# A change to a kernel

A Trainium2 kernel in raw Bass. Each change is traced through the code before it is run; then its result is given, and at the end why.

## The inputs

From the reference program:

~~~python
D_MODEL = 2048
BATCH = 1
SEQ = 256
DEPTH = 1
MEM_LEN = 256
EPS = 1e-6
NEG_INF = -1e30
ROPE_THETA = 500000.0
Q_BLOCK = 128
DA_HEADS = 8
DA_DK = 64
DA_DV = 2 * DA_DK
NSA_HEADS = 16
NSA_GROUPS = 4
NSA_HPG = NSA_HEADS // NSA_GROUPS
NSA_DK = 64
CMP_LEN = 32
CMP_STRIDE = 16
CMP_HIDDEN = 128
SEL_LEN = 64
SEL_TOPK = 16
WINDOW = 512
FORCE_BONUS = 100.0
ROPE_DIM = DA_DK // 4
X_HEADS = 4
X_DH = 128
PEER_HEADS = 8
PEER_NKEYS = 128
PEER_EXPERTS = PEER_NKEYS * PEER_NKEYS
PEER_DQ = 256
PEER_TOPK = 16
PEER_CHUNK = 128
SPLIT_SIZES = (DA_HEADS * 2 * DA_DK, DA_HEADS * 2 * DA_DK, DA_HEADS * DA_DV,
               NSA_HEADS * NSA_DK, 6 * NSA_GROUPS * NSA_DK, NSA_HEADS * 3, 2 * D_MODEL)
IN_COLS = sum(SPLIT_SIZES)
SPLIT_POINTS = [int(o) for o in np.cumsum(SPLIT_SIZES)[:-1]]
kernel_name = 'hybrid_diffattn_nsa_peer_block'
~~~

The reference program's inputs, by name, type and shape:

~~~text
x: float32 [1, 256, 2048]
mem: float32 [1, 256, 2048]
positions: int32 [1, 256]
norm_mix_g: float32 [1, 2048]
w_in: float32 [1, 2048, 9776]
da_lambda_q1: float32 [1, 64]
da_lambda_k1: float32 [1, 64]
da_lambda_q2: float32 [1, 64]
da_lambda_k2: float32 [1, 64]
da_subln_g: float32 [1, 128]
nsa_cmp_pos: float32 [1, 32, 64]
nsa_cmpk_w1: float32 [1, 2048, 128]
nsa_cmpk_w2: float32 [1, 128, 64]
nsa_cmpv_w1: float32 [1, 2048, 128]
nsa_cmpv_w2: float32 [1, 128, 64]
w_branch_da: float32 [1, 1024, 2048]
w_branch_nsa: float32 [1, 1024, 2048]
w_out: float32 [1, 2048, 2048]
norm_x_g: float32 [1, 2048]
norm_mem_g: float32 [1, 2048]
w_xq: float32 [1, 2048, 512]
w_xkv: float32 [1, 2048, 1024]
w_xo: float32 [1, 512, 2048]
norm_ffn_g: float32 [1, 2048]
peer_wq: float32 [1, 2048, 2048]
peer_keys1: float32 [1, 128, 128]
peer_keys2: float32 [1, 128, 128]
peer_u: float32 [1, 16384, 2048]
peer_v: float32 [1, 16384, 2048]
norm_final_g: float32 [2048]
~~~

## The kernel

This version passes the check below. Parts that the changes do not touch are left out, as marked.

~~~python
import math
from contextlib import ExitStack
import numpy as np
import concourse.bass as bass
from concourse import mybir
F32 = mybir.dt.float32
U32 = mybir.dt.uint32
I32 = mybir.dt.int32
F32R = mybir.dt.float32r
ALU = mybir.AluOpType
ACT = mybir.ActivationFunctionType
AX = mybir.AxisListType
P = 128
D = 2048
S = 256
C = S // P
KT = D // P
NW = 512
# ... lines 19 to 26 left out
N_H, N_G, N_DK = 16, 4, 64
ZQ, ZK, ZV, NQ, NKV = 0, 1024, 2048, 3072, 4096
QKV_COLS = NKV + 6 * N_G * N_DK
NG_COLS = N_H * 3
BG = QKV_COLS + NG_COLS
K_CMP, V_CMP, K_SEL, V_SEL, K_WIN, V_WIN = (NKV + 256 * n for n in range(6))
ATT_SCALE = DA_DK ** -0.5
LAMBDA_INIT = 0.8 - 0.6 * math.exp(-0.3 * 0)
# ... lines 35 to 40 stand in the diff
PH, PK, NKEYS = 8, 16, 128
UNITS = PH * C
# ... lines 43 to 57 left out
T_CMP = T_QKV + K_CMP // NW
# ... lines 59 to 87 left out
        self.eng, self.sem, self.n, self.var, self.per = eng, sem, 0, None, 0
# ... lines 89 to 98 left out
def block_program(nc, x, mem, positions, norm_mix_g, w_in, lq1, lk1, lq2, lk2, subln_g, cmp_pos, ck1, ck2,
                  cv1, cv2, w_bda, w_bnsa, w_out, norm_x_g, norm_mem_g, w_xq, w_xkv, w_xo, norm_ffn_g,
                  peer_wq, keys1, keys2, peer_u, peer_v, norm_final_g, out):
    ctx = ExitStack()
    with ctx:
        def sb(name, shape, dt=F32):
            return ctx.enter_context(nc.sbuf_tensor(name, shape, dt))
        def sem(name):
            return ctx.enter_context(nc.semaphore(name))
# ... lines 108 to 120 left out
        xr = at_kb("xr", 48, [P, 2, KT, S], F32R)
# ... lines 122 to 124 left out
        orr = at_kb("orr", RES_KB, [P, 2, KT, S], F32R)
        xr2 = at_kb("xr2", 80 + 32, [P, 2, KT, S], F32R)
# ... lines 127 to 131 left out
        z = big[:, 0:C * QKV_COLS].rearrange("p (c n) -> p c n", c=C)
        gates_flat = big[:, C * QKV_COLS:]
# ... lines 134 to 139 stand in the diff
        xg = [big[:, 2048:4096], big[:, 9088:11136]]
        gmem, gmix, square_a = (big[:, n * D:(n + 1) * D] for n in (1, 2, 3))
# ... lines 142 to 151 left out
        arena = att[:, :]
        rot = arena[:, 0:1024].rearrange("p (k n) -> p k n", k=4)
        twice = arena[:, 3968:6016].rearrange("p (t c g h d) -> p t c g h d", t=2, c=C, g=N_G, h=2)
        rot_b = arena[:, 6016:6144].rearrange("p (k n) -> p k n", k=4)
        xsT = arena[:, 0:2048].rearrange("p (t g s) -> p t g s", t=2, g=N_G)
        blk = arena[:, 2048:2048 + 2 * 960].rearrange("p (t l g n) -> p t l g n", t=2, l=CMP_LEN // 2, g=N_G)
        dT = arena[:, 0:512].rearrange("p (t s) -> p t s", t=2)
        nqT = arena[:, 512:1024].rearrange("p (t s) -> p t s", t=2)
        kT = arena[:, 1024:1280]
        Sc, Pr, at = ([m[:, f:f + 1024].rearrange("p (b n) -> p b n", b=2) for m in (arena, later)] for f in (1536, 2560, 3584))
# ... lines 162 to 168 stand in the diff
        ox = later[:, 4608:5632].rearrange("p (c n) -> p c n", c=C)
        raw_pieces = [wq[:, s, :, :] for s in range(8)] + [later[:, f:f + KS * NW].rearrange("p (k n) -> p k n", k=KS) for f in (2048, 3072, 5120)] + [wb[:, s, :, :] for s in range(8)] + [product_t[:, f:f + KS * NW].rearrange("p (k n) -> p k n", k=KS) for f in (0, KS * NW)]
# ... lines 171 to 174 left out
        kxT = sb("kxT", [P, X_H, S])
# ... lines 176 to 178 left out
        cm_add = sb("cm_add", [P, C, N_CMP])
        cm_mul = sb("cm_mul", [P, C, N_CMP])
# ... lines 181 to 190 stand in the diff
        rope = sb("rope", [P, 6, C, ROPE_HALF])
        inv = sb("inv", [P, ROPE_HALF])
# ... lines 193 to 204 left out
        coef = sb("coef", [P, 4])
        tmp3 = sb("tmp3", [P, 3 * N_DK])
# ... lines 207 to 213 stand in the diff
        kxT_flat = kxT[:, :, :].rearrange("p h s -> p (h s)")
        wk = vmem_flat[:, 0:256].rearrange("p (t n) -> p t n", t=2)
# ... lines 216 to 237 left out
        psum = ctx.enter_context(nc.psum_tensor("banks", [P, 8 * NW], F32))
        B = [psum[:, n * NW:(n + 1) * NW] for n in range(8)]
        V_BANKS = (B[4:8], B[0:4])
        vacc = psum[:, 4 * NW:8 * NW]
# ... lines 242 to 261 left out
        cmp_staged, blk_ready, hid_ready, hid_done, cmp_ready, cmp_done = map(sem, ("cmp_staged", "blk_ready", "hid_ready", "hid_done", "cmp_ready", "cmp_done"))
        staged, sc_ready, sc_free, nm_ready, exp_done = map(sem, ("staged", "sc_ready", "sc_free", "nm_ready", "exp_done"))
# ... lines 264 to 269 stand in the diff
        pool_turns, pe_turns, dve_turns = map(sem, ("pool_turns", "pe_turns", "dve_turns"))
# ... lines 271 to 287 left out
                eng.wait_ge(u_landed[r], UNITS * 64 + 16 * turn)
# ... lines 289 to 295 stand in the diff
            return m.rearrange("(s k p) n -> s p k n", k=KS, p=P)
# ... lines 297 to 300 left out
        def _(sp):
            def mem_quarter(q):
                cols = slice(q * NW, (q + 1) * NW)
# ... lines 304 to 306 left out
            def x_quarter(q):
                cols = slice(q * NW, (q + 1) * NW)
# ... lines 309 to 324 left out
            with sp.Fori(0, T_CMP + 1 - T_QKV) as i:
                for n in range(PIECES):
                    load(n, i + T_QKV, wi[n][:, :, bass.ds(i * NW, NW)])
# ... lines 328 to 330 left out
            for n in range(PIECES):
                load(n, first + T_QKV, wi[n][:, :, first * NW:(first + 1) * NW])
                m, ls = (ck1, cv1)[n // HP], slice(n % HP * 4, n % HP * 4 + 4)
                sp.dma_start(w1[:, n // HP, ls, :], m[0].rearrange("(l p) h -> p l h", p=P)[:, ls, :]).then_inc(w1_landed, 16)
            with sp.Fori(T_CMP + 2 - T_QKV, N_QKV) as i:
                for n in range(PIECES):
                    load(n, i + T_QKV, wi[n][:, :, bass.ds(i * NW, NW)])
            for n in range(PIECES):
                load(n, T_NG, wi[n][:, :, QKV_COLS:BG], NG_COLS)
            with sp.Fori(0, N_BG) as i:
                for n in range(PIECES):
                    load(n, i + T_BG, wi[n][:, :, bass.ds(i * NW + BG, NW)])
            br = (pieces_of(w_bda[0]), pieces_of(w_bnsa[0]))
            with sp.Fori(0, N_BR) as i:
                for n in range(PIECES):
                    load(n, i + T_BR, br[n // 4][n % 4][:, :, bass.ds(i * NW, NW)])
# ... lines 347 to 353 left out
            with sp.Fori(1, N_WO) as i:
                for n in range(PIECES):
                    load(n, i + T_WO, wo[n][:, :, bass.ds(i * NW, NW)])
# ... lines 357 to 409 left out
        def _(pool):
# ... lines 411 to 419 left out
            link(nc.gpsimd.memset(cm_mul[:, :, :], 1.0))
            for m, fill in ((cm_add, NEG), (cm_mul, 0.0)):
                nc.gpsimd.affine_select(out=m[:, :, :], in_=m[:, :, :], compare_op=ALU.is_ge, fill=fill,
                                        base=-(CMP_LEN - 1), pattern=[[P, C], [-CMP_STRIDE, N_CMP]],
                                        channel_multiplier=1).then_inc(consts_ready, 1)
            nc.gpsimd.iota(iota16[:, :], pattern=[[1, PK]], base=0, channel_multiplier=0,
# ... lines 426 to 432 stand in the diff
                      (pos_i[:, 0:1], positions[0, 0:P].rearrange("(p o) -> p o", o=1)),
                      (pos_i[:, 1:2], positions[0, P:S].rearrange("(p o) -> p o", o=1))]
            assert len(smalls) == N_SMALL
# ... lines 436 to 446 left out
            for t, base in enumerate((K_CMP, V_CMP)):
                for c in range(C):
# ... lines 449 to 454 stand in the diff
                for j in range(2):
                    pool.wait_ge(dT_ready, g * 2 + j)
                    pool.sem_inc(pool_turns, 1)
                    nc.gpsimd.tensor_copy(dqk[:, :, 0, :], z[:, :, bass.ds(g * 256 + (ZQ + 128 * j), 128)])
                    nc.gpsimd.tensor_copy(dqk[:, :, 1, :], z[:, :, bass.ds(g * 256 + (ZK + 128 * j), 128)]).then_inc(staged, 1)
                    if j == 0:
                        pool.wait_ge(kT_ready, g)
                        pool.sem_inc(pool_turns, 1)
                        nc.gpsimd.tensor_copy(kks[:, :, 0, :], z[:, :, bass.ds(g * 64 + K_SEL, 64)])
                        nc.gpsimd.tensor_copy(kks[:, :, 1, :], z[:, :, bass.ds(g * 64 + K_WIN, 64)]).then_inc(staged, 1)
                    pool.wait_ge(nqT_ready, g * 2 + j)
                    pool.sem_inc(pool_turns, 1)
                    for k in range(2):
                        last = nc.gpsimd.tensor_copy(nqs[:, :, :, k, :], z[:, :, bass.ds(g * 256 + (NQ + 128 * j), 128)].rearrange("p c (t d) -> p c t d", t=2))
# ... lines 469 to 474 left out
            def fetch_u(u, j, par):
# ... lines 476 to 479 left out
                nc.gpsimd.indirect_dma_start(u_ring[:, r, :], None, peer_u[0],
                                             bass.IndirectOffsetOnAxis(ap=idx_u[par][:, j:j + 1], axis=0)).then_inc(u_landed[r], 16)
            def fetch_v(u, j, par):
# ... lines 483 to 486 left out
                nc.gpsimd.indirect_dma_start(v_ring[:, r, :], None, peer_v[0],
                                             bass.IndirectOffsetOnAxis(ap=idx_v[par][:, j:j + 1], axis=0)).then_inc(v_landed[r], 16)
# ... lines 489 to 493 left out
            def fetch_last(j):
# ... lines 495 to 501 left out
                nc.gpsimd.indirect_dma_start(last_slot(j), None, peer_v[0],
                                             bass.IndirectOffsetOnAxis(ap=idx_v[1][:, j:j + 1], axis=0)
# ... lines 504 to 518 left out
            def step(u, par, more=True):
# ... lines 520 to 574 left out
        def _(pe):
# ... lines 576 to 580 left out
            def transpose_all(bank, tiles):
                for src, col in tiles:
                    p, m = src.shape
                    last = nc.tensor.transpose(bank[0:m, col:col + p], src, ident[0:p, 0:p])
                return last
# ... lines 586 to 632 left out
            pe.wait_ge(small_landed, 16 * N_SMALL)
            transposes(G_POS, [(raw[0:CMP_LEN, 1, :], 0)])
# ... lines 635 to 645 left out
            pe.wait_ge(cmp_staged, 1)
            for t in range(2):
                for c in range(C):
                    transposes(G_CMP + 2 * t + c, [(twice[:, t, c, g, :, :].rearrange("p h d -> p (h d)"), g * P) for g in range(N_G)])
            for tile in range(T_CMP + 2, T_NG):
                whole(tile, xr)
            for n in range(PIECES):
# ... lines 653 to 655 left out
                for k in range(KS):
                    kk = n * KS + k
                    w_h, w_l = (ws[:, n % WR, t, k, 0:NG_COLS] for t in range(2))
                    dst = B[0][0:NG_COLS, 0:S]
# ... lines 660 to 666 left out
            for t in range(2):
                pe.wait_ge(blk_ready, t + 1)
                for l in range(CMP_LEN // 2):
                    last = nc.tensor.matmul(B[5 + t][:, 0:60], w1[:, t, l, :], blk[:, t, l, :, :].rearrange("p g n -> p (g n)"),
                                            start=(l == 0), stop=(l == CMP_LEN // 2 - 1))
                last.then_inc(hid_ready, 1)
            pe.wait_ge(act_steps, 3)
# ... lines 674 to 683 stand in the diff
            def score(U, u, pairs):
                pe.wait_ge(sc_free, U + 1)
# ... lines 686 to 695 left out
            def values(U, products, evs=None):
                pe.wait_ge(at_ready, U + 2)
                pe.wait_ge(ev_done, (U if evs is None else evs) + 1)
                pe.sem_inc(pe_turns, 1)
                for dst, terms in products:
                    for n, (a, v) in enumerate(terms):
                        last = nc.tensor.matmul(dst, a, v, start=(n == 0), stop=(n == len(terms) - 1))
                last.then_inc(pv_ready, 1)
            with pe.Fori(0, N_G) as g:
                for j in range(2):
                    step = g * 2 + j
                    U = [g * 12 + (6 * j + u) for u in range(6)]
                    def fill(n):
                        part(step + T_BG, step + T_BG, n, xr)
                    def S_(u):
                        c = u % 2
                        nk = (c + 1) * P
                        if u < 2:
                            score(U[u], u, [(dT[64 * m:64 * m + 64, 0, c * P:(c + 1) * P], dT[64 * m:64 * m + 64, 1, 0:nk]) for m in range(2)])
                        else:
                            score(U[u], u, [(nqT[64 * m:64 * m + 64, u // 2 - 1, c * P:(c + 1) * P], kT[64 * m:64 * m + 64, 0:nk]) for m in range(2)])
                    def TP(u):
                        c = u % 2
                        if u < 2:
                            probs_T(U[u], u, c + 1, da_ready, step * 2 + (c + 1))
                        else:
                            probs_T(U[u], u, 2 * (c + 1), exp_done, U[u] + 1 + LAG)
                    def PV(u):
                        c = u % 2
                        a = at[0][:, u % 2, :]
                        kcs = range(c + 1)
                        if u < 2:
                            values(U[u], [(B[7][:, 0:P], [(a[:, kc * P:(kc + 1) * P], z[:, kc, bass.ds(g * 256 + (ZV + 128 * j), 128)]) for kc in kcs])])
# ... lines 729 to 738 stand in the diff
                    transpose_all(B[4], [(dqk[:, c, t, :], (2 * t + c) * P) for t in range(2) for c in range(C)]).then_inc(dT_ready, 1)
# ... lines 740 to 748 left out
                    pe.wait_ge(dT_free, step + 1)
# ... lines 750 to 752 left out
                    S_(0)
                    pe.wait_ge(nqT_free, step + 1)
# ... lines 755 to 771 stand in the diff
                    fill(4)
# ... lines 773 to 779 stand in the diff
                    fill(5)
                    PV(3), TP(4)
                    fill(6)
                    PV(4), TP(5)
# ... lines 784 to 1078 left out
        def _(act):
            A = nc.scalar.activation
# ... lines 1081 to 1085 left out
            def squares(count, dst, src, junk):
                if count:
                    act.wait_ge(sq_done, count)
                A(junk, src, ACT.Square, accum_out=dst).then_inc(sq_done, 1)
# ... lines 1090 to 1092 left out
            def hi(n, tile, cols=NW):
# ... lines 1094 to 1096 left out
                A(ws[:, q % WR, 0, :, 0:cols], wraw[:, q % WR, :, 0:cols], ACT.Copy).then_inc(w_hi, 1)
# ... lines 1098 to 1101 left out
            A(warm[:, :], ident[:, 0:1], ACT.Square)
            def evac_hi(n, number, dst):
                act.wait_ge(tp_ready[n % 2], n // 2 + 1)
                A(dst, four(n), ACT.Copy).then_inc(hi_done, 1)
# ... lines 1106 to 1115 left out
            def copy_acc(c, tile, acc, dst, norm):
                acc_wait(c, tile, acc)
                act.wait_ge(rstd_done, norm_count(norm, c))
                A(dst, B[c], ACT.Copy, scale=rstd[:, 2 * norm + c:2 * norm + c + 1]).then_inc(acc_free[c], 1)
            def evac(n, dst, src):
                act.wait_ge(tp_ready[n % 2], n // 2 + 1)
                A(dst, src, ACT.Copy).then_inc(tp_free[n % 2], 1)
# ... lines 1123 to 1153 left out
            A(rope[:, 4, :, :], rope[:, 2, :, :], ACT.Sin)
            A(rope[:, 5, :, :], rope[:, 3, :, :], ACT.Sin).then_inc(sin_done, 1)
            def qkv_tile(i):
                for n in range(PIECES):
                    hi(n, i + T_QKV)
                for c in range(C):
                    copy_acc(c, i + T_QKV, i + T_QKV, z[:, c, bass.ds(i * NW, NW)], 1)
# ... lines 1161 to 1173 left out
            acc_wait(1, T_NG, T_NG)
            A(gnT[:, :], B[0][0:NG_COLS, 0:S], ACT.Copy).then_inc(acc_free[0], 1)
# ... lines 1176 to 1191 stand in the diff
                act.wait_ge(nm_ready, U + 1)
                act.wait_ge(pt_ready, U + 1)
                for m in range(2):
                    last = A(Pr[x][:, u % 2, m * nk:(m + 1) * nk], Sc[x][:, u % 2, m * nk:(m + 1) * nk], ACT.Exp,
                             bias=nmx[:, u % 2, m:m + 1], accum_out=sums[:, u, 1 + m:2 + m])
                last.then_inc(exp_done, 1)
            def x_exps(v):
                act.wait_ge(nm_ready, 48 + v + 1)
                act.wait_ge(pt_ready, 48 + v + 1)
                for m in range(2):
                    last = A(Pr[1][:, v % 2, m * S:(m + 1) * S], B[X_BANKS[v]][:, m * S:(m + 1) * S], ACT.Exp,
                             scale=X_SCALE, bias=x_nmx[:, v, m:m + 1], accum_out=sums[:, v, 1 + m:2 + m])
                last.then_inc(exp_done, 1)
            def copy_pt(U, u, nt, x=0):
                act.wait_ge(pt_ready, U + 1 + LAG)
                act.wait_ge(pv_ready, U + 1)
                A(at[x][:, u % 2, 0:nt * P], B[6][:, 0:nt * P], ACT.Copy).then_inc(at_ready, 1)
            with act.Fori(0, N_G) as g:
                for j in range(2):
                    step = g * 2 + j
                    U = [g * 12 + (6 * j + u) for u in range(6)]
                    act.wait_ge(sc_ready, U[0] + LAG)
                    act.wait_ge(dT_ready, step + 1)
                    A(dT, B[4].rearrange("p (t s) -> p t s", t=2), ACT.Copy).then_inc(dT_free, 1)
                    if j == 0:
                        act.wait_ge(kT_ready, g + 1)
                        A(kT, B[5][:, 0:S], ACT.Copy).then_inc(kT_free, 1)
                    act.wait_ge(nqT_ready, step + 1)
                    A(nqT, B[2].rearrange("p (t s) -> p t s", t=2), ACT.Copy).then_inc(nqT_free, 1)
                    nt = [1, 2, 2, 4, 2, 4]
                    nks = [P, 2 * P] * 3
                    tile = step + T_BG
# ... lines 1224 to 1226 left out
                    copy_pt(U[0], 0, nt[0])
                    hi(1, tile)
# ... lines 1229 to 1241 stand in the diff
                    exps(U[5], 5, nks[5])
                    copy_pt(U[4], 4, nt[4])
# ... lines 1244 to 1247 left out
                    for c in range(C):
                        acc_wait(c, step + T_BG, step + T_BG)
                        A(gates[:, c, bass.ds(g * 1024 + 512 * j, NW)], B[c], ACT.Tanh, scale=rhalf[:, c:c + 1]).then_inc(acc_free[c], 1)
            def mix_hi(i):
                for c in range(C):
                    act.wait_ge(tp_ready[c], i + (G_MIX // 2 + 1))
                    A(xr[:, 0, bass.ds(i * 4, 4), c * P:(c + 1) * P], four(c), ACT.Copy).then_inc(hi_done, 1)
# ... lines 1255 to 1267 left out
            def x2_hi(i):
                for c in range(C):
                    act.wait_ge(tp_ready[c], i + (G_X2 // 2 + 1))
                    A(xr2[:, 0, bass.ds(i * 4, 4), c * P:(c + 1) * P], four(c), ACT.Copy).then_inc(hi_done, 1)
# ... lines 1272 to 1301 left out
            def h_square(q, c):
                act.wait_ge(h_done, 2 * N_WO + 4 * c + q + 1)
                A(stage_b[:, c, :], h[:, c, q * NW:(q + 1) * NW], ACT.Square, accum_out=h_ssq[:, c, q:q + 1]).then_inc(h_sq, 1)
# ... lines 1305 to 1320 left out
            def query_tile(i):
                for c in range(C):
# ... lines 1323 to 1326 left out
                    A(stage_b[:, c, :], B[c], ACT.Copy, scale=rstd[:, 6 + c:7 + c]).then_inc(acc_free[c], 1)
                    act.wait_ge(acc_free[c], i + (A_PQ + 2))
                    act.sem_inc(act_steps, 1)
                for c in range(C):
                    act.wait_ge(tp_ready[c], i * 2 + (GQ // 2 + 1))
                    A(qpT[:, :, c * P:(c + 1) * P], four(c), ACT.Copy).then_inc(tp_free[c], 1)
                for hh in range(2):
                    act.wait_ge(tp_ready[hh], i * 2 + (GQ // 2 + 2))
                    A(scores[:, bass.ds(i * 1024 + 512 * hh, 512)] if not isinstance(i, int) else scores[:, i * 1024 + 512 * hh:i * 1024 + 512 * hh + 512],
                      B[2 + hh], ACT.Copy).then_inc(tp_free[hh], 1)
            def route_softmax(u):
                act.wait_ge(route_scores, u + 1)
                A(ex[:, :], sc16[:, :], ACT.Exp, bias=nsc[:, :], accum_out=exs[:, 0:1]).then_inc(route_exp, 1)
            def h0_query(c):
# ... lines 1341 to 1345 left out
                A(stage_b[:, c, 0:HW], B[c][:, 0:HW], ACT.Copy, scale=rstd[:, 6 + c:7 + c]).then_inc(act_steps, 1)
# ... lines 1347 to 1359 left out
            A(x_at[1], B[6], ACT.Copy).then_inc(at_ready, 1)
# ... lines 1361 to 1373 left out
            for c in range(C):
                A(stage_b[:, c, HW:2 * HW], B[4 + c][:, 0:HW], ACT.Copy, scale=rstd[:, 6 + c:7 + c]).then_inc(acc_free[c], 1)
# ... lines 1376 to 1382 left out
            def gelu(par, u):
                act.wait_ge(dot_done, u * 16 + (16 + RING))
                A(act_u[:, :], dots[:, par, :], ACT.Gelu, scale=rstd[:, 6 + par:7 + par]).then_inc(gelu_done, 1)
            def diagonals(par, u, js):
                for j in js:
                    act.wait_ge(v_used, u * 16 + (j + 1))
                    A(diag[:, j % RING, :], ident[:, :], ACT.Copy, scale=ga[:, par, j:j + 1]).then_inc(diag_ready, 1)
# ... lines 1390 to 1413 left out
            def last_diagonals(ps):
                for p in ps:
                    act.wait_ge(v_used, (UNITS - 1) * 16 + (p + 1))
                    A(diag[:, p % RING, :], ident[:, :], ACT.Copy, scale=ga[:, 1, 2 * p:2 * p + 1]).then_inc(diag_ready, 1)
# ... lines 1418 to 1421 left out
            for q in range(4):
                act.wait_ge(h_last, q + 1)
                A(product[:, q * NW:(q + 1) * NW], h[:, 1, q * NW:(q + 1) * NW], ACT.Square, accum_out=last_ssq[:, q:q + 1]).then_inc(last_sq, 1)
            act.wait_ge(pre_done, 2)
            act.wait_ge(last_rstd, 1)
            for q in range(2):
                cols = slice(q * NW, (q + 1) * NW)
                A(xn3[:, 1, cols], xn3[:, 1, cols], ACT.Copy, scale=rstd[:, 10:11]).then_inc(y_act, 1)
        @block.vector
        def _(dve):
# ... lines 1432 to 1463 left out
            def lo(n, tile, cols=NW):
                q = n + AHEAD
                dve.wait_ge(w_hi, tile * PIECES + (q + 1))
                V.tensor_tensor(ws[:, q % WR, 1, :, 0:cols], wraw[:, q % WR, :, 0:cols], ws[:, q % WR, 0, :, 0:cols].bitcast(F32),
                                ALU.subtract).then_inc(w_split, 1)
            def next_cols(n, cols, following):
                return cols if n + AHEAD < PIECES else following
            def evac_lo(n, number, pair):
                dve.wait_ge(hi_done, number + 1)
                V.tensor_tensor(pair[1], B[2 + n % 2].rearrange("p (t s) -> p t s", t=4), pair[0].bitcast(F32),
                                ALU.subtract).then_inc(tp_free[n % 2], 1)
# ... lines 1475 to 1505 left out
            V.tensor_copy(posT[:, :], B[2][:, 0:CMP_LEN]).then_inc(tp_free[0], 1)
# ... lines 1507 to 1514 left out
            dve.wait_ge(small_landed, 16 * N_SMALL)
            link(V.tensor_copy(rope[:, 0, :, 0], pos_i[:, :]))
            link(V.tensor_tensor(rope[:, 1, :, :], rope[:, 0, :, 0:1].broadcast_to([P, C, ROPE_HALF]),
                                 inv[:, :].unsqueeze(1).broadcast_to([P, C, ROPE_HALF]), ALU.mult))
# ... lines 1519 to 1529 left out
            V.reduce_sum(lamb[:, 0:2], lamp.rearrange("p (t d) -> p t d", t=2), axis=AX.X).then_inc(lam_in, 1)
# ... lines 1531 to 1536 left out
            def rotate(c, first, n, room):
# ... lines 1538 to 1540 left out
                cc = cos[:, c, :].unsqueeze(1).broadcast_to([P, n, ROPE_HALF])
                ss = sin[:, c, :].unsqueeze(1).broadcast_to([P, n, ROPE_HALF])
# ... lines 1543 to 1546 left out
                V.tensor_tensor(x1, t[0], t[1], ALU.subtract)
# ... lines 1548 to 1550 left out
            for tiles, parts, room in ((4, [(ZQ, 32)], rot), (8, [(NQ, 16)], rot), (9, [(K_CMP, 4)], rot), (11, [(K_SEL, 4), (K_WIN, 4)], rot_b)):
# ... lines 1552 to 1554 left out
                if tiles == N_QKV:
                    for n in range(PIECES):
                        lo(n, T_QKV + N_QKV - 1, next_cols(n, NW, NG_COLS))
                        if n in (1, 4):
# ... lines 1559 to 1561 left out
                            for odd in range(2):
                                rows = slice(64 * odd, 64 * odd + 64)
                                for lh in range(2):
                                    seen = xsT[rows, t, :, 16 * lh:16 * lh + 240].rearrange("p g (n l o) -> p o l g n", o=2, l=8)[:, odd]
                                    place = posT[rows, 16 * lh:16 * lh + 16].rearrange("p (l o) -> p o l", o=2)[:, odd]
# ... lines 1567 to 1572 stand in the diff
                for c in range(C):
                    dve.wait_ge(acc_free[c], T_QKV + tiles + 1)
# ... lines 1575 to 1577 left out
                if K_CMP // NW < tiles:
# ... lines 1579 to 1586 left out
            link(V.tensor_tensor(lamb[:, 4:5], lamb[:, 3:4], lamb[:, 2:3], ALU.subtract))
            link(V.tensor_scalar(lamb[:, 5:6], lamb[:, 4:5], -LAMBDA_INIT, None, ALU.add))
            neg_lam = lamb[:, 5:6]
            def softmax_in(U, u, nk, mask, x=0):
# ... lines 1591 to 1594 left out
                pv = psum[:, S_BANK[b] * NW:(S_BANK[b] + 2) * NW].rearrange("p (m n) -> p m n", m=2)[:, :, 0:nk]
                V.scalar_tensor_tensor(out=sv, in0=pv, scalar=ATT_SCALE, in1=mask.unsqueeze(1).broadcast_to([P, 2, nk]),
                                       op0=ALU.mult, op1=ALU.add).then_inc(sc_free, 1)
                dve.wait_ge(sc_free, U + 1 + LAG)
                link(V.reduce_max(mx[:, b, :], sv, axis=AX.X))
                V.tensor_scalar(nmx[:, b, :], mx[:, b, :], -1.0, None, ALU.mult).then_inc(nm_ready, 1)
            with dve.Fori(0, N_G) as g:
                link.loop(g, ATT_STEPS)
                for j in range(2):
                    step = g * 2 + j
                    U = [g * 12 + (6 * j + u) for u in range(6)]
# ... lines 1606 to 1616 left out
                    def EV(u):
                        c = u % 2
                        dve.wait_ge(pv_ready, U[u] + 1 + LAG)
                        if u < 2:
                            out_u = z[:, c, bass.ds(g * 256 + (ZQ + 128 * j), 128)]
# ... lines 1622 to 1625 left out
                            if c == 1:
                                dve.wait_ge(subln_sq, step * 2 + 2)
                                V.tensor_scalar(ms2[:, 1, :], ms2[:, 0, :], 1.0 / DA_DV, EPS, ALU.mult, ALU.add).then_inc(subln_ms, 1)
                            return
                        t = u // 2 - 1
                        link(V.tensor_copy(sums[:, u, 0:1], csum[:, 2 * c + t:2 * c + t + 1]))
# ... lines 1632 to 1641 stand in the diff
                            out_u = z[:, c, bass.ds(g * 256 + (ZQ + 128 * j), 128)]
                            V.scalar_tensor_tensor(out=out_u, in0=out_u, scalar=ms2[:, 2, c:c + 1], in1=subg[:, :],
                                                   op0=ALU.mult, op1=ALU.mult).then_inc(subln_done, 1)
# ... lines 1645 to 1667 stand in the diff
                link.end(N_G)
            def branch_tile(i):
# ... lines 1670 to 1676 left out
                for c in range(C):
# ... lines 1678 to 1682 left out
                    V.scalar_tensor_tensor(out=stage_a[:, c, :], in0=gates[:, c, bass.ds(i * NW, NW)], scalar=1.0, in1=B[c],
# ... lines 1684 to 1687 left out
                for c in range(C):
# ... lines 1689 to 1693 left out
                    V.scalar_tensor_tensor(out=half_mix, in0=gates[:, c, bass.ds(i * NW + D, NW)], scalar=1.0, in1=B[4 + c],
# ... lines 1695 to 1698 left out
            def mix_lo(i):
                for c in range(C):
                    dve.wait_ge(hi_done, i * 2 + (H_MIX + c + 1))
                    V.tensor_tensor(xr[:, 1, bass.ds(i * 4, 4), c * P:(c + 1) * P], B[2 + c].rearrange("p (t s) -> p t s", t=4),
                                    xr[:, 0, bass.ds(i * 4, 4), c * P:(c + 1) * P].bitcast(F32), ALU.subtract).then_inc(tp_free[c], 1)
            def residual(i):
                for c in range(C):
# ... lines 1706 to 1709 left out
                    hv = h[:, c, bass.ds(i * NW, NW)]
                    V.scalar_tensor_tensor(out=hv, in0=B[c], scalar=0.5, in1=hv, op0=ALU.mult, op1=ALU.add).then_inc(acc_free[c], 1)
                for c in range(C):
                    dve.wait_ge(acc_free[c], i + (T_WO + 2))
                    dve.sem_inc(h_done, 1)
                    V.tensor_tensor(stage_a[:, c, :], h[:, c, bass.ds(i * NW, NW)], gx[:, bass.ds(i * NW, NW)], ALU.mult).then_inc(xn_done, 1)
            def x2_lo(i):
                for c in range(C):
                    dve.wait_ge(hi_done, i * 2 + (H_X2 + c + 1))
                    V.tensor_tensor(xr2[:, 1, bass.ds(i * 4, 4), c * P:(c + 1) * P], B[2 + c].rearrange("p (t s) -> p t s", t=4),
                                    xr2[:, 0, bass.ds(i * 4, 4), c * P:(c + 1) * P].bitcast(F32), ALU.subtract).then_inc(tp_free[c], 1)
# ... lines 1721 to 1741 left out
            def XEV(v):
# ... lines 1743 to 1745 left out
                V.tensor_tensor(ox[:, c, 256 * hp:256 * hp + 256].rearrange("p (m d) -> p m d", m=2), bank[:, 0:256].rearrange("p (m d) -> p m d", m=2),
                                rec[:, 2 * v:2 * v + 2].unsqueeze(2).broadcast_to([P, 2, P]), ALU.mult).then_inc(ev_done, 1)
# ... lines 1748 to 1751 left out
            def XMX(v):
                dve.wait_ge(sc_ready, 48 + v + 1 + LAG)
                link(V.reduce_max(x_max[:, v, :], B[X_BANKS[v]].rearrange("p (m n) -> p m n", m=2), axis=AX.X))
# ... lines 1755 to 1922 left out
            def step(u, par, route_next, weigh_last=True):
# ... lines 1924 to 2020 left out
~~~

## The check

Each version is built for the chip and then run in the instruction-level simulator with its race detector on. The run must end, and the outputs must be finite and agree with the reference within bounds. A version can fail by a data race, a semaphore race, a deadlock, NaN or inf, wrong values, a read of memory that it has not written, or a refusal by the build. The simulator fills memory that was never written with NaN and refuses most reads of bytes that still belong to an earlier tile. The race detector takes semaphore waits and drains, with what follows from them, as order. Queue order serves between TensorE's matmuls and transposes, except in the row-tile case below; on another engine it does not order a compute instruction's write after an earlier compute instruction's read, whatever the distance. It also counts as data races, when nothing orders them, two engines on one PSUM bank and 32-partition quadrant, reads included; two matmuls from different row tiles of one tiling mode into one bank and quadrant; and two Pool instructions in which different Q7 cores both read or both write the same 16 partitions, the cores being counted from each operand's start partition. A wait on an engine's compute instruction covers its earlier compute instructions. Most reads of SBUF or PSUM bytes last written under another tensor's name are refused, padding included.

## Change 1, to the kernel above

~~~diff
--- before.py
+++ after.py
@@ -35,6 +35,8 @@
 ROPE_HALF = 8
 ROPE_INV = [float(np.float32(500000.0) ** np.float32(-2 * i / 16)) for i in range(ROPE_HALF)]
 CMP_LEN, CMP_STRIDE = 32, 16
+CMP_ROWS = 32
+CS_AT = 480
 N_CMP = (S - CMP_LEN) // CMP_STRIDE + 1
 X_H, X_DH = 4, 128
 X_SCALE = X_DH ** -0.5
@@ -134,6 +136,8 @@
         gates = gates_flat.rearrange("p (c n) -> p c n", c=C)
         xn = gates_flat[:, 0:C * D].rearrange("p (c d) -> p c d", c=C)
         mn = gates_flat[:, C * D:].rearrange("p (c d) -> p c d", c=C)
+        hid_v = gates_flat[:, CMP_LEN * P:CMP_LEN * P + N_G * 2 * CMP_ROWS].rearrange("p (g n) -> p g n", g=N_G)
+        vc_pairs = z[:, 0, K_CMP:K_CMP + 2 * N_G * N_DK]
         w1 = gates_flat[:, 0:CMP_LEN * P].rearrange("p (t l h) -> p t l h", t=2, l=CMP_LEN // 2)
         stage_a = big[:, 1024:2048].rearrange("p (c n) -> p c n", c=C)
         mng = [mng_t[:, c, :] for c in range(C)]
@@ -162,7 +166,9 @@
         dqk = arena[:, 4608:5120].rearrange("p (c t n) -> p c t n", c=C, t=2)
         nqs = arena[:, 5120:5632].rearrange("p (c t k d) -> p c t k d", c=C, t=2, k=2)
         kks = arena[:, 1280:1536].rearrange("p (c k d) -> p c k d", c=C, k=2)
-        pcT = arena[0:N_CMP, 5632:6144].rearrange("p (t s) -> p t s", t=2)
+        pcT = arena[0:2 * CMP_ROWS, 5632:5888]
+        cs_wide = arena[:, 5888:6016].rearrange("p (c t n) -> p c t n", c=C, t=2)
+        cs_flat = arena[:, 5888:6016].rearrange("p (m n) -> p m n", m=2 * C)[:, :, 0:N_CMP]
         x_at = [later[:, f:f + 512] for f in (3584, 2048)]
         qxT = later[:, 0:1024].rearrange("p (h s) -> p h s", h=X_H)
         oxT = later[:, 1024:2048].rearrange("p (h s) -> p h s", h=X_H)
@@ -181,10 +187,10 @@
         gn = sb("gn", [P, C, NG_COLS])
         gnT = sb("gnT", [NG_COLS, S])
         posT = sb("posT", [P, CMP_LEN])
-        w2 = sb("w2", [P, 2, N_DK])
-        hid = sb("hid", [P, 2, N_G * N_CMP])
-        kcT = sb("kcT", [64, N_G * N_CMP])
-        vc = sb("vc", [N_CMP, N_G * N_DK])
+        w2 = sb("w2", [P, 3, N_DK])
+        hid = sb("hid", [P, N_G * N_CMP])
+        kcT = sb("kcT", [P, N_G * N_CMP])
+        kc_now = sb("kc_now", [P, N_CMP])
         lamb = sb("lamb", [P, 8])
         subg = sb("subg", [P, DA_DV])
         pos_i = sb("pos_i", [P, C], I32)
@@ -207,7 +213,6 @@
         x_max, x_nmx = (tmp3[:, f:f + 2 * X_H].rearrange("p (v m) -> p v m", v=X_H) for f in (16, 32))
         last_ssq, last_msq = tmp3[:, 0:4], tmp3[:, 4:8]
         h_ssq, h_msq = (tmp3[:, f:f + 8].rearrange("p (c q) -> p c q", c=C) for f in (48, 56))
-        cs = sb("cs", [P, C, 2, N_CMP])
         cmx = sb("cmx", [P, 4])
         csum = sb("csum", [P, 4])
         vmem_flat = vmem[:, :, :].rearrange("p c n -> p (c n)")
@@ -264,6 +269,7 @@
         da_ready, pt_ready, at_ready, pv_ready, ev_done = map(sem, ("da_ready", "pt_ready", "at_ready", "pv_ready", "ev_done"))
         dT_ready, dT_free, nqT_ready, nqT_free, kT_ready, kT_free, cs_ready, cs_free, pcT_ready, pcT_free = map(sem, (
             "dT_ready", "dT_free", "nqT_ready", "nqT_free", "kT_ready", "kT_free", "cs_ready", "cs_free", "pcT_ready", "pcT_free"))
+        pads_ready, kc_ready = sem("pads_ready"), sem("kc_ready")
         cm_ready, cexp_done, cp_ready = map(sem, ("cm_ready", "cexp_done", "cp_ready"))
         subln_sq, subln_ms, subln_rstd, subln_done, mix_ready, h_done = map(sem, ("subln_sq", "subln_ms", "subln_rstd", "subln_done", "mix_ready", "h_done"))
         idx_ready, idx_v_ready = map(sem, ("idx_ready", "idx_v_ready"))
@@ -289,7 +295,7 @@
         x_v = x[0].rearrange("(c p) d -> p c d", p=P)
         mem_v = mem[0].rearrange("(c p) d -> p c d", p=P)
         out_v = out[0].rearrange("(c p) d -> p c d", p=P)
-        N_SMALL = 13
+        N_SMALL = 14
         def head_wide(piece):
             return piece.rearrange("p k n -> p (k n)").rearrange("p (k n) -> p k n", k=HK)
         def pieces_of(m):
@@ -426,7 +432,7 @@
                            allow_small_or_imprecise_dtypes=True).then_inc(consts_ready, 1)
             smalls = [(raw[0:CMP_LEN, 1, 0:64], cmp_pos[0]), (raw[0:CMP_LEN, 1, 64:128], cmp_pos[0]),
                       (raw[:, 2, :], keys1[0]), (raw[:, 3, :], keys2[0]),
-                      (w2[:, 0, :], ck2[0]), (w2[:, 1, :], cv2[0]),
+                      (w2[:, 0, :], ck2[0]), (w2[:, 1, :], ck2[0]), (w2[:, 2, :], cv2[0]),
                       (lam4[:, 0, :], lq1[0].partition_broadcast(P)), (lam4[:, 1, :], lk1[0].partition_broadcast(P)),
                       (lam4[:, 2, :], lq2[0].partition_broadcast(P)), (lam4[:, 3, :], lk2[0].partition_broadcast(P)),
                       (subg[:, :], subln_g[0].partition_broadcast(P)),
@@ -449,6 +455,9 @@
                     for half in range(2):
                         last = nc.gpsimd.tensor_copy(twice[:, t, c, :, half, :], z[:, c, base:base + 256].rearrange("p (g d) -> p g d", g=N_G))
             last.then_inc(cmp_staged, 1)
+            pool.wait_ge(cmp_staged, 1)
+            nc.gpsimd.memset(vc_pairs[0:2 * CMP_ROWS, :], 0.0).then_inc(pads_ready, 1)
+            nc.gpsimd.memset(hid_v, 0.0).then_inc(pads_ready, 1)
             pool.wait_ge(rope_done, 2)
             pool.wait_ge(blk_ready, 2)
             with pool.Fori(0, N_G) as g:
@@ -674,10 +683,10 @@
             for c in range(C):
                 transposes(G_NG + c, [(gnT[:, c * P:(c + 1) * P], 0)])
             pe.wait_ge(hid_done, 2)
-            nc.tensor.matmul(B[7][0:64, 0:60], w2[:, 0, :], hid[:, 0, :], start=True, stop=True)
+            nc.tensor.matmul(B[7][:, 0:60], w2[:, 0:2, :].rearrange("p k d -> p (k d)"), hid[:, :], start=True, stop=True)
             for g in range(N_G):
-                last = nc.tensor.matmul(B[7][0:N_CMP, 64 + g * 64:128 + g * 64], hid[:, 1, g * N_CMP:(g + 1) * N_CMP],
-                                        w2[:, 1, :], start=True, stop=True)
+                last = nc.tensor.matmul(B[7][0:2 * CMP_ROWS, 64 + g * 64:128 + g * 64], hid_v[:, g, :],
+                                        w2[:, 2, :], start=True, stop=True)
             last.then_inc(cmp_ready, 1)
             pe.wait_ge(cmp_done, 2)
             pe.wait_ge(rope_done, 2)
@@ -729,10 +738,12 @@
                         else:
                             if u == 2:
                                 pe.wait_ge(pcT_free, step + 1)
-                            values(U[u], [
-                                (B[7][:, 0:64], [(pcT[:, u // 2 - 1, c * P:(c + 1) * P], vc[:, bass.ds(g * 64, 64)])]),
-                                (B[7][:, 64:128], [(a[:, kc * P:(kc + 1) * P], z[:, kc, bass.ds(g * 64 + V_SEL, 64)]) for kc in kcs]),
-                                (B[7][:, 128:192], [(a[:, (c + 1 + kc) * P:(c + 2 + kc) * P], z[:, kc, bass.ds(g * 64 + V_WIN, 64)]) for kc in kcs])])
+                            t = u // 2 - 1
+                            at_cmp, at_sel, at_win = (128 * c, 192 + 64 * c + 64 * t, 384 + 64 * t)
+                            both = [(B[7][:, at_cmp:at_cmp + 128], [(pcT[:, c * P:(c + 1) * P], z[0:2 * CMP_ROWS, 0, bass.ds(g * 128 + K_CMP, 128)])])]
+                            values(U[u], (both if t == 0 else []) + [
+                                (B[7][:, at_sel:at_sel + 64], [(a[:, kc * P:(kc + 1) * P], z[:, kc, bass.ds(g * 64 + V_SEL, 64)]) for kc in kcs]),
+                                (B[7][:, at_win:at_win + 64], [(a[:, (c + 1 + kc) * P:(c + 2 + kc) * P], z[:, kc, bass.ds(g * 64 + V_WIN, 64)]) for kc in kcs])])
                     pe.wait_ge(staged, g * 5 + (1, 4)[j])
                     pe.wait_ge(sc_free, U[0] + 1)
                     pe.sem_inc(pe_turns, 1)
@@ -755,17 +766,20 @@
                     pe.sem_inc(pe_turns, 1)
                     S_(1)
                     pe.wait_ge(ev_done, U[0] + 1)
+                    pe.wait_ge(kc_ready, g + 1)
                     pe.sem_inc(pe_turns, 1)
                     for c in range(C):
                         for t in range(2):
-                            last = nc.tensor.matmul(B[7][:, (2 * c + t) * N_CMP:(2 * c + t + 1) * N_CMP],
-                                                    nqT[0:64, t, c * P:(c + 1) * P], kcT[:, bass.ds(g * N_CMP, N_CMP)],
+                            rows = slice(64 * t, 64 * t + 64)
+                            last = nc.tensor.matmul(B[6 + t][:, CS_AT + c * N_CMP:CS_AT + (c + 1) * N_CMP],
+                                                    nqT[rows, t, c * P:(c + 1) * P], kc_now[rows, :],
                                                     start=True, stop=True)
                     last.then_inc(cs_ready, 1)
                     fill(1)
-                    TP(0), S_(2)
+                    S_(2)
+                    pe.wait_ge(cs_free, step + 1)
+                    TP(0)
                     fill(2)
-                    pe.wait_ge(cs_free, step + 1)
                     PV(0), TP(1), S_(3)
                     fill(3)
                     PV(1), TP(2), S_(4)
@@ -773,7 +787,7 @@
                     pe.wait_ge(cp_ready, step + 1)
                     pe.wait_ge(at_ready, U[2] + 2)
                     pe.sem_inc(pe_turns, 1)
-                    transpose_all(B[6], [(cs[:, c, t, :], (2 * t + c) * P) for t in range(2) for c in range(C)]).then_inc(pcT_ready, 1)
+                    transpose_all(B[6], [(cs_wide[:, c, :, :].rearrange("p t n -> p (t n)"), c * P) for c in range(C)]).then_inc(pcT_ready, 1)
                     S_(5)
                     pe.wait_ge(pcT_free, step + 1)
                     TP(3), PV(2)
@@ -1176,16 +1190,24 @@
             act.sem_inc(acc_free[1], 1)
             act.wait_ge(acc_free[0], T_NG + 2)
             act.sem_inc(act_steps, 1)
+            act.wait_ge(hid_ready, 1)
+            A(hid[:, :], B[5][:, 0:60], ACT.Gelu).then_inc(hid_done, 1)
+            act.wait_ge(pads_ready, 2)
+            act.wait_ge(hid_ready, 2)
             for t in range(2):
-                act.wait_ge(hid_ready, t + 1)
-                A(hid[:, t, :], B[5 + t][:, 0:60], ACT.Gelu).then_inc(hid_done, 1)
+                last = A(hid_v[:, :, t * CMP_ROWS:t * CMP_ROWS + N_CMP], B[6][:, 0:60].rearrange("p (g n) -> p g n", g=N_G), ACT.Gelu)
+            last.then_inc(hid_done, 1)
             act.wait_ge(rhalf_ready, 1)
             for c in range(C):
                 act.wait_ge(tp_ready[c], G_NG // 2 + 1)
                 A(gn[:, c, :], B[2 + c][:, 0:NG_COLS], ACT.Tanh, scale=rhalf[:, c:c + 1]).then_inc(tp_free[c], 1)
             act.wait_ge(cmp_ready, 1)
-            A(kcT[:, :], B[7][0:64, 0:60], ACT.Copy).then_inc(cmp_done, 1)
-            A(vc[:, :], B[7][0:N_CMP, 64:320], ACT.Copy).then_inc(cmp_done, 1)
+            A(kcT[:, :], B[7][:, 0:60], ACT.Copy).then_inc(cmp_done, 1)
+            for t in range(2):
+                rows = slice(t * CMP_ROWS, (t + 1) * CMP_ROWS)
+                last = A(vc_pairs[rows, :].rearrange("p (g t d) -> p g t d", g=N_G, t=2)[:, :, t, :],
+                         B[7][rows, 64:320].rearrange("p (g d) -> p g d", g=N_G), ACT.Copy)
+            last.then_inc(cmp_done, 1)
             act.wait_ge(lam_in, 1)
             A(lamb[:, 2:4], lamb[:, 0:2], ACT.Exp).then_inc(lam_exp, 1)
             def exps(U, u, nk, x=0):
@@ -1229,13 +1251,13 @@
                     exps(U[2], 2, nks[2])
                     copy_pt(U[1], 1, nt[1])
                     act.wait_ge(cm_ready, step + 1)
-                    A(cs[:, :, :, :].rearrange("p c t n -> p (c t n)"), cs[:, :, :, :].rearrange("p c t n -> p (c t n)"), ACT.Exp).then_inc(cexp_done, 1)
+                    A(cs_flat, cs_flat, ACT.Exp).then_inc(cexp_done, 1)
                     hi(2, tile)
                     exps(U[3], 3, nks[3])
                     copy_pt(U[2], 2, nt[2])
                     hi(3, tile)
                     act.wait_ge(pcT_ready, step + 1)
-                    A(pcT, B[6][0:N_CMP].rearrange("p (t s) -> p t s", t=2), ACT.Copy).then_inc(pcT_free, 1)
+                    A(pcT, B[6][0:2 * CMP_ROWS, 0:S], ACT.Copy).then_inc(pcT_free, 1)
                     exps(U[4], 4, nks[4])
                     copy_pt(U[3], 3, nt[3])
                     hi(4, tile)
@@ -1567,6 +1589,8 @@
                                     last = V.tensor_tensor(blk[rows, t, 8 * lh:8 * lh + 8, :, :], seen,
                                                            place.unsqueeze(2).unsqueeze(3).broadcast_to([64, 8, N_G, N_CMP]), ALU.add)
                             last.then_inc(blk_ready, 1)
+                            if t == 1:
+                                link(V.memset(arena[:, 5888:6016], 0.0))
                     for n in range(PIECES - AHEAD):
                         lo(n, T_NG, NG_COLS)
                 done = tiles
@@ -1632,10 +1656,14 @@
                         link(V.reciprocal(rec[:, 2:5], sums[:, u, 0:3]))
                         link(V.tensor_tensor(coef[:, 1:4], rec[:, 2:5], gn[:, c, bass.ds(g * 12 + (6 * j + 3 * t), 3)], ALU.mult))
                         tv = tmp3[:, :].rearrange("p (b d) -> p b d", b=3)
-                        link(V.tensor_tensor(tv, B[7][:, 0:3 * N_DK].rearrange("p (b d) -> p b d", b=3),
+                        link(V.tensor_tensor(tv, value_blocks(c, t),
                                              coef[:, 1:4].unsqueeze(2).broadcast_to([P, 3, N_DK]), ALU.mult))
                         V.reduce_sum(z[:, c, bass.ds(g * 256 + (NQ + 128 * j + 64 * t), 64)],
                                      tmp3[:, :].rearrange("p (b d) -> p d b", b=3), axis=AX.X).then_inc(ev_done, 1)
+                    def value_blocks(c, t):
+                        if c == 0:
+                            return psum[:, 7 * NW - 64:8 * NW].rearrange("p (b d) -> p b d", b=3)[:, :, 64 + 64 * t:128 + 64 * t]
+                        return B[7][:, 128:NW].rearrange("p (b d) -> p b d", b=3)[:, :, 64 * t:64 * t + 64]
                     def head_norm():
                         dve.wait_ge(subln_rstd, step + 1)
                         for c in range(C):
@@ -1645,23 +1673,25 @@
                     def compressed_in():
                         dve.wait_ge(cs_ready, step + 1)
                         dve.wait_ge(pcT_ready, step)
+                        both = psum[:, 6 * NW:8 * NW].rearrange("p (t n) -> p t n", t=2)
                         for c in range(C):
-                            last = V.scalar_tensor_tensor(out=cs[:, c, :, :], in0=B[7][:, 30 * c:30 * c + 30].rearrange("p (t n) -> p t n", t=2),
+                            last = V.scalar_tensor_tensor(out=cs_wide[:, c, :, 0:N_CMP], in0=both[:, :, CS_AT + c * N_CMP:CS_AT + (c + 1) * N_CMP],
                                                           scalar=ATT_SCALE, in1=cm_add[:, c, :].unsqueeze(1).broadcast_to([P, 2, N_CMP]),
                                                           op0=ALU.mult, op1=ALU.add)
                         last.then_inc(cs_free, 1)
                         dve.wait_ge(cs_free, step + 1)
-                        flat = cs[:, :, :, :].rearrange("p c t n -> p (c t) n")
-                        link(V.reduce_max(cmx[:, :], flat, axis=AX.X))
-                        V.tensor_tensor(flat, flat, cmx[:, :].unsqueeze(2).broadcast_to([P, 4, N_CMP]), ALU.subtract).then_inc(cm_ready, 1)
+                        link(V.reduce_max(cmx[:, :], cs_flat, axis=AX.X))
+                        V.tensor_tensor(cs_flat, cs_flat, cmx[:, :].unsqueeze(2).broadcast_to([P, 4, N_CMP]), ALU.subtract).then_inc(cm_ready, 1)
                     def compressed_out():
                         dve.wait_ge(cexp_done, step + 1)
-                        flat = cs[:, :, :, :].rearrange("p c t n -> p (c t) n")
-                        link(V.reduce_sum(csum[:, :], flat, axis=AX.X))
+                        link(V.reduce_sum(csum[:, :], cs_flat, axis=AX.X))
                         for c in range(C):
-                            last = V.tensor_tensor(cs[:, c, :, :], cs[:, c, :, :], cm_mul[:, c, :].unsqueeze(1).broadcast_to([P, 2, N_CMP]), ALU.mult)
+                            last = V.tensor_tensor(cs_wide[:, c, :, 0:N_CMP], cs_wide[:, c, :, 0:N_CMP], cm_mul[:, c, :].unsqueeze(1).broadcast_to([P, 2, N_CMP]), ALU.mult)
                         last.then_inc(cp_ready, 1)
                     tile = step + T_BG
+                    if j == 0:
+                        dve.wait_ge(cmp_done, 1)
+                        V.tensor_copy(kc_now[:, :], kcT[:, bass.ds(g * N_CMP, N_CMP)]).then_inc(kc_ready, 1)
                     SM(0), SM(1), difference(0), compressed_in(), difference(1), lo(0, tile), SM(2), lo(1, tile)
                     EV(0), SM(3), lo(2, tile), EV(1), compressed_out(), SM(4), lo(3, tile)
                     SM(5), EV(2), lo(4, tile), EV(3), lo(5, tile), head_norm(), EV(4), lo(6, tile), lo(7, tile), EV(5)
~~~

### Trace

1. The diff, in order.
- Constants `CMP_ROWS`, `CS_AT`.
- New views of `big`: `hid_v`, `vc_pairs`.
- `arena`: `pcT` narrows to [64, 256]; `cs_wide` and `cs_flat` sit at 5888:6016.
- Tensors: `w2` gets 3 slots, `hid` one, `kcT` 128 rows; `kc_now` is new; `vc` and `cs` go.
- Semaphores `pads_ready`, `kc_ready`; `N_SMALL` 14 and one more DMA.
- Pool: two memsets.
- PE: second compression layer, value columns of B[7], compressed scores in B[6] and B[7], an earlier `cs_free` wait, 64-row transposes.
- ACT: gelus, copies, exp, `pcT`.
- DVE: a memset, `value_blocks`, `compressed_in`, `compressed_out`, the `kc_now` copy.

2. Space and small loads. The list `smalls` has 2+2+3+4+1+2 = 14 entries, so the assert holds and every wait uses `N_SMALL`. Bytes per partition: `w2` +256, `hid` -240, `vc` -1024, `cs` -240, `kc_now` +60; the total shrinks.

3. Does the `vc_pairs` memset destroy live K or V? K_CMP is 4096 and V_CMP 4352, so it covers `z[0:64, 0, 4096:4608]`, the raw compressed K and V of chunk 0. Their printed reader is the copy into `twice`. `pool.wait_ge(cmp_staged, 1)` waits for the last copy, and a wait covers earlier ones. Apart from the new product's read of `vc_pairs` itself, later reads use K_SEL and beyond, ZQ, ZK, ZV or NQ, outside the range. Tiles 9 and 10 write z from 4608 up. No loss.

4. `hid_v` is `gates_flat[4096:4352]`, just past `w1` (0:4096), inside `mn` and `gates[c=1]`. Could `mn` still be needed? The consumer lines are left out. Its gain `gmem` lies at big 2048:4096, which z tiles 4 to 7 overwrite, and the product has its own tensor `mng_t`; the memset follows tile 8 and its rotation. Nothing printed reads `mn` later. At the other end, gates of step 0 are written by ACT after its `cmp_ready` wait, by which time the `hid_v` matmuls are complete.

5. Compression arithmetic. `hid` = gelu of B[5], 60 columns. ACT waits `pads_ready` 2 and `hid_ready` 2, then writes gelu of B[6] into columns 0:15 and 32:47 of each group; the rest is zero. `hid_done` reaches 2 on the last one. PE: `w2[:, 0:2, :]` gives 128 output rows, the second 64 a copy of the first, since both slots hold `ck2`. The V matmul has M=64: rows 0-14 and 32-46 are v, all others 0. ACT copies rows 0:32 into block t=0 and 32:64 into block t=1, at legal starts 0 and 32; the off-diagonal blocks stay at the memset's 0. PE's `cmp_done` 2 covers both copies. So rows 15-31 and 47-63 are defined too.

6. `cs_wide` pads. DVE's memset of 5888:6016 overlaps `twice`, columns 3968:6016; the last 128 are exactly t=1, c=1, g=3. Is PE done reading them? The memset follows the t=1 `blk` adds, which read `xsT` for t=1, the evacuated product of those same transposes. The wait line is left out, but the data the add consumes already depends on that transpose. Later arena users: `rot_b` starts at 6016, `nqs` ends at 5632, `pcT` ends at 5888. The pads stay 0. The extra `link` comes before `link.loop`; in the loop the links number as before (reduce_max, reduce_sum, and the same four in EV).

7. `kc_now`. At j=0 DVE waits `cmp_done` 1, copies `kcT[:, 15g:15g+15]` and raises `kc_ready` to g+1; PE waits g+1. For g=1 the overwrite follows DVE's own wait on `cs_ready` of step 1, after which PE's reads for g=0 are over. For g=3, 45:60 is in bounds. ACT's first `cmp_done` increment is the `kcT` copy, so value 1 means that copy.

8. Compressed scores. Row tile 0 writes B[6], row tile 64 writes B[7], columns 480:495 and 495:510. The Trainium skill says two row tiles must not be in one bank together; here each bank gets one row tile. `nqs` duplicates each head over k, so rows 64:128 of `nqT` hold the same head. Is B[6] still being read by ACT? `ev_done` U[0]+1 means the preceding EV(5), whose `pv_ready` followed `at_ready` from its `copy_pt`. At step 0 `cmp_done` 2 covers ACT's reads of B[6] and B[7]. DVE reads both banks, raises `cs_free`, and PE waits for it before TP(0) writes B[6] and before PV(0) writes B[7]. ACT's next B[6] read, `copy_pt(U[0])`, needs TP(0). The K=64 `pcT` product later puts row tile 0 into B[7], ordered after row tile 64 by the same `cs_free`.

9. Could the earlier wait deadlock? TP(0) already waited for `difference(0)`. DVE now also has to reach `compressed_in`, the very next call, which needs `cs_ready` (already issued by PE) and the preceding step's `pcT_ready`. S_(2) needs only SM(0). SM(2) comes after `compressed_in` and S_(2) is ahead of TP(0). ACT's exp of U[0] needs an older TP, not this one. No cycle.

10. Value columns.
- u=2: 0:128, 192:256, 384:448.
- u=3: 128:256, 256:320, 384:448.
- u=4: 256:320, 448:512.
- u=5: 320:384, 448:512.

`value_blocks` for c=0 starts at 7·512-64 with blocks of 192; after slicing, offsets in B[7] are 64t, 192+64t, 384+64t. For c=1: 128+64t, 256+64t, 384+64t. All match. Does u=4's compressed part, 64:128, survive u=3? Yes: u=3 starts at 128. u=5's, 192:256, survives u=4, which starts at 256. u=3 overwrites u=2's selected block at 192:256 only after EV(2), through `ev_done`. The skill states that a group's first matmul clears bits, not data, over the bank, so retained columns stay readable; each group runs contiguously.

11. Probability transposes. `cs_wide[:, c]` is 64 wide, giving rows 32t+n in B[6][0:64, 128c:128c+128]; `at_ready` U[2]+2 precedes them. `pcT` copies [64, 256]. Product with `vc_pairs` of g: column 64t+d gets head t only, because of the zero blocks. The next step's `pcT` write follows `pcT_ready`, after PV(2) and PV(3) on PE. `cs_wide` rewrites wait `pcT_ready` step. `csum[2c+t]` matches the (c t) order of `cs_flat`.

12. Forecast. No fault was found. The riskiest new access is scoring into B[6], shared with the probability transposes; `pe.wait_ge(cs_free, step + 1)` ahead of `TP(0)` closes it on one side and the `ev_done` wait on the other. What remains open is the left-out use of `mn` and of the arena. The version is expected to pass.

Verdict before the run: it passes the check (chance of passing: 86 in 100).

### Result

The version passed the check.

## Why change 1 passed

A near version failed with a data race:

~~~text
PsumBankConflict: PSUM bank conflict (core 0): PE WRITE(banks) and the earlier DVE READ(banks) both use PSUM bank 6, partitions 0-31, and nothing orders them: the earlier instruction is DVE instruction #264 and engine PE is only synchronized with DVE instructions through #262.
[cut]
~~~

From that version to this one:

~~~diff
--- before.py
+++ after.py
@@ -777,7 +777,8 @@
                     last.then_inc(cs_ready, 1)
                     fill(1)
-                    TP(0), S_(2)
+                    S_(2)
+                    pe.wait_ge(cs_free, step + 1)
+                    TP(0)
                     fill(2)
-                    pe.wait_ge(cs_free, step + 1)
                     PV(0), TP(1), S_(3)
                     fill(3)
~~~

The change moves half of the compressed scores into bank 6: `B[6 + t][:, CS_AT + c * N_CMP:...]` puts t=0 in B[6] and t=1 in B[7]. DVE reads both banks in `compressed_in`, through `both = psum[:, 6 * NW:8 * NW]`, and `last.then_inc(cs_free, 1)` marks the end of those reads. Bank 6 is also where the probability transposes go: ACT's `copy_pt` evacuates `B[6][:, 0:nt * P]`. So the first `TP(0)` after the scores must wait for `cs_free`, and `pe.wait_ge(cs_free, step + 1)` now stands directly before it.

In the near version `TP(0), S_(2)` came first and the wait followed `fill(2)`, guarding `PV(0)`, which writes bank 7, and what follows it, but not `TP(0)`. That was enough while all scores lay in B[7]. Its message fits: a PE write against a DVE read in bank 6, with PE synchronized through DVE #262 and the reader #264. The pair is likely `TP(0)` and a read in `compressed_in`; the message gives no source line. Disjoint columns (480 to 509 against the transposes' low columns) do not help: the Trainium skill's PSUM page makes bank and 32-partition quadrant the unit of collision, reads included, as does the check.

On a chip. No chip run of this version is shown, and a pass in the simulator leaves that open.

The trace in hindsight. The forecast was right. Step 8 decided it: it names `cs_free` as the order between DVE's reads of B[6] and `TP(0)`, and the near run confirms that this order is needed. Step 9's absence of a deadlock is borne out by the run. Step 2's figures net to -1188 bytes per partition, so "the total shrinks" holds. Step 8's "columns 480:495 and 495:510" are correct. Steps 4 and 6 rested on left-out lines (the use of `mn`, the wait before the `blk` adds); the pass settles both for the simulator.

To carry over. When a PSUM result is moved into a bank that another producer reuses, check that the wait on its reader stands before the first later write to that bank, even where the columns are disjoint.
